# A change to a kernel

A Trainium2 kernel in raw Bass. Each change is traced through the code before it is run; then its result is given, and at the end why.

## The inputs

From the reference program:

~~~python
D_MODEL = 1024
BATCH = 1
SEQ = 512
DEPTH = 2
DEC_BATCH = 1
DEC_SEQ = 64
PAST_LEN = 128
CHUNK = 64
N_PAR_LAYERS = (DEPTH + 1) // 2
N_GM_LAYERS = DEPTH // 2
POOL_WINDOWS = (2, 4, 8, 16)
POOL_GROUPS = 4
POOL_GROUP_DIM = D_MODEL // 8
POOL_WIDTH = POOL_GROUPS * POOL_GROUP_DIM
POOL_STATE = max(POOL_WINDOWS) - 1
N_HEADS = 8
HEAD_DIM = D_MODEL // 16
N_KV_HEADS = 4
Q_PER_KV = N_HEADS // N_KV_HEADS
ATT_WIDTH = N_HEADS * HEAD_DIM
N_IDX_HEADS = 8
IDX_DIM = 64
TOPK_MAX = 256
Q_BLOCK = 128
ROPE_THETA = 500000.0
MIX_WIDTH = POOL_WIDTH + ATT_WIDTH
GM_CHUNK = 128
GM_HALF = D_MODEL
GM_GROUPS = 8
GM_GROUP_DIM = GM_HALF // GM_GROUPS
N_EXPERT_GROUPS = 4
EXPERTS_PER_GROUP = 8
N_EXPERTS = N_EXPERT_GROUPS * EXPERTS_PER_GROUP
TOPK_IN_GROUP = 2
D_EXPERT = D_MODEL // 4
MOE_BLOCK = 128
RMS_EPS = 1e-6
LN_EPS = 1e-5
kernel_name = "hybrid_pool_dsa_gmlp_hmoe_stream_step"
~~~

The reference program's inputs, by name, type and shape:

~~~text
x_prompt: float32 [1, 512, 1024]
x_sample: float32 [1, 64, 1024]
cache_k: float32 [1, 1, 128, 4, 64]
cache_v: float32 [1, 1, 128, 4, 64]
cache_idx_k: float32 [1, 1, 128, 64]
state_pool: float32 [1, 1, 15, 512]
norm_mix: float32 [2, 1024]
norm_ffn: float32 [2, 1024]
norm_final: float32 [1024]
par_w_in: float32 [1, 1024, 2120]
par_pool_w: float32 [1, 4, 128, 128]
par_pool_scale: float32 [1, 512]
par_w_out: float32 [1, 1024, 1024]
gm_w_in: float32 [1, 1024, 2048]
gm_ln_g: float32 [1, 1024]
gm_ln_b: float32 [1, 1024]
gm_ws: float32 [1, 8, 128, 128]
gm_bs: float32 [1, 8, 128]
gm_w_out: float32 [1, 1024, 1024]
moe_router_group: float32 [2, 1024, 4]
moe_router_expert: float32 [2, 1024, 32]
moe_w_gate: float32 [2, 32, 1024, 256]
moe_w_up: float32 [2, 32, 1024, 256]
moe_w_down: float32 [2, 32, 256, 1024]
~~~

## The kernel

This version passes the check below. Parts that the changes do not touch are left out, as marked.

~~~python
from contextlib import ExitStack
import numpy as np
import concourse.bass as bass
from concourse import mybir
F32 = mybir.dt.float32
F32R = mybir.dt.float32r
BF16 = mybir.dt.bfloat16
I32 = mybir.dt.int32
U32 = mybir.dt.uint32
ALU = mybir.AluOpType
ACT = mybir.ActivationFunctionType
AX = mybir.AxisListType
P = 128
D = 1024
C = D // P
TP, TS = 512, 64
T = TP + TS
PAST = 128
ROWS = [P] * (TP // P) + [TS]
T0 = [P * j for j in range(len(ROWS))]
NT = len(ROWS)
PW_ = 512
NG = 4
HIST = 15
NH, NKV, HD = 8, 4, 64
NIH = 8
QKV = 1608
QC = QKV // 4
OQ, OK_, OV, OQI, OKI, OWI = 0, 512, 768, 1024, 1536, 1600
NE, EG, NGRP = 32, 8, 4
FE = 256
BLK = 64
# ... lines 33 to 39 stand in the diff
NEG_SEL = -3.4e38
NEG = -1.0e30
LINE = HIST + TP + HIST + TS
XP0, XS0 = HIST, HIST + TP + HIST
HALF = T // 2
SCALE = HD ** -0.5
CON = {}
# ... lines 47 to 53 left out
def constants():
    con = np.zeros((P, NCON), np.float32)
    def put(name, a):
        lo, hi = CON[name]
# ... lines 58 to 81 left out
def build(nc, a, out):
    es = ExitStack()
    with es:
        sb = lambda name, shape, dt=F32: es.enter_context(nc.sbuf_tensor(name, shape, dt))
        sem = lambda name: es.enter_context(nc.semaphore(name))
        ps = [es.enter_context(nc.psum_tensor(f"bank{i}", [P, 512], F32)) for i in range(8)]
# ... lines 88 to 93 left out
        hT = sb("hT", [P, C, T])
        ring_at = place()
        ring = sb("ring", [P, 24576])
        mid = sb("mid", [P, 7168])
        dw_at = place()
        dw = sb("dw", [P, 2, C, 512])
# ... lines 100 to 103 left out
        pscale = sb("pscale", [P, NG])
# ... lines 105 to 107 left out
        cell = sb("cell", [1, 6])
        tab = sb("tab", [P, NPB, 2], I32)
        m8 = sb("m8", [P, 8])
        gates = sb("gates", [P, NT, 2])
        gix = sb("gix", [P, 2, 2], I32)
        six = sb("six", [P, 2, 2], I32)
        ovf = sb("ovf", [P, NOV + 2], I32)
        def c_(name, n=None):
            lo, hi = CON[name]
# ... lines 117 to 128 left out
        pool_out = rl.rearrange("p a n -> p (a n)").rearrange("p (a n) -> p a n", a=2)
        sm = cut(ring, 1024).rearrange("p (a n) -> p a n", a=2)
        pr = cut(ring, 1024).rearrange("p (a n) -> p a n", a=2)
        pT = cut(ring, 1024).rearrange("p (a n) -> p a n", a=2)
        kdc = pT.rearrange("p a n -> p (a n)")[:, 0:640].rearrange("p (a n) -> p a n", a=5)
        kd = cut(ring, 1024).rearrange("p (b a n) -> p b a n", b=2, a=4)
        at[0] = 8192
        R = cut(ring, NT * QKV).rearrange("p (j n) -> p j n", j=NT)
# ... lines 137 to 141 left out
        kic = cut(ring, 64)
# ... lines 143 to 148 left out
        wsr = ring[:, 20480:21504].rearrange("p (g n) -> p g n", g=8)
# ... lines 150 to 154 left out
        ckr = mid[:, 2048:2304]
        dT = mid[:, 0:4 * T].rearrange("p (g t) -> p g t", g=NG)
        line = mid[:, 2304:2304 + NG * LINE].rearrange("p (g t) -> p g t", g=NG)
# ... lines 158 to 211 left out
        s_con, s_small, s_xl = sem("con_loaded"), sem("small_loaded"), [sem(f"x_loaded{j}") for j in range(NT)]
        s_cache, s_gain, s_wr = sem("cache_loaded"), sem("gain_loaded"), sem("router_loaded")
        s_dw, s_dwf = [sem(f"dense_loaded{b}") for b in range(2)], sem("dense_used")
        s_pwl, s_gml = sem("pool_w_loaded"), sem("gmlp_small_loaded")
        s_ssq, s_h, s_tp, s_ht = sem("squares"), sem("rows_normed"), sem("rows_turned"), sem("hT_written")
# ... lines 217 to 220 left out
        s_res = sem("residual_added")
        s_pps, s_pev = sem("proj_done"), sem("proj_copied")
        s_dup, s_rope, s_tt, s_te = sem("keys_doubled"), sem("roped"), sem("heads_turned"), sem("heads_copied")
        s_is, s_ie, s_ia, s_mb = sem("index_scores"), sem("index_relu"), sem("index_added"), sem("mask_made")
        s_m0, s_pz = sem("mask0_made"), sem("line_zeroed")
        s_s, s_sm, s_nm, s_ex = sem("scores"), sem("scores_masked"), sem("neg_max"), sem("exp_done")
        s_pr, s_ptp, s_pte = sem("probs"), sem("probs_turned"), sem("probsT_copied")
        s_pv, s_oe = sem("pv_done"), sem("heads_out")
        s_pc, s_dt, s_yp, s_ype = sem("pool_chain"), sem("pool_diff"), sem("pool_y"), sem("pool_y_copied")
        s_pot, s_poe = sem("pool_state_turned"), sem("pool_state_copied")
# ... lines 231 to 237 left out
        s_wst, s_wsm, s_gps, s_gev = sem("ws_turned"), sem("ws_masked"), sem("gm_in_done"), sem("gelu_done")
# ... lines 239 to 243 left out
        s_xg = [[sem(f"gathered{l}{b}") for b in range(2)] for l in L2]
        s_sc = [[sem(f"scattered{l}{b}") for b in range(2)] for l in L2]
# ... lines 246 to 250 left out
        s_cry, o_cry = ([sem(f"{n}{l}") for l in L2] for n in ("carried", "ov_carried"))
        o_wgu, o_wd, o_xg, o_t, o_te, o_gu = ([sem(f"ov_{n}{l}") for l in L2] for n in
                                              ("gate_up_loaded", "down_loaded", "gathered", "turned", "xT", "gate_up"))
# ... lines 254 to 269 stand in the diff
        @block.sync
        def _(sp):
            def dense(q):
                if q >= 2:
                    sp.wait_ge(s_dwf, q - 1)
                if q < 4:
                    lo = PW_ + order(q)
                    src = a["par_w_in"][0, :, lo:lo + QC].rearrange("(p c) n -> p c n", c=C)
                elif q == 4:
                    src = a["par_w_in"][0, :, 0:PW_].rearrange("(p c) n -> p c n", c=C)
                elif q < 7:
                    src = a["par_w_out"][0, :, (q - 5) * 512:(q - 4) * 512].rearrange("(c p) n -> p c n", c=C)
                elif q < 11:
                    lo = [1024, 1536, 0, 512][q - 7]
                    src = a["gm_w_in"][0, :, lo:lo + 512].rearrange("(p c) n -> p c n", c=C)
                else:
                    src = a["gm_w_out"][0, :, (q - 11) * 512:(q - 10) * 512].rearrange("(p c) n -> p c n", c=C)
                sp.dma_start(dw[:, q % 2, :, 0:src.shape[2]], src).then_inc(s_dw[q % 2], 16)
            def load_gain(n):
                src = [a["norm_mix"][0], a["norm_ffn"][0], a["norm_mix"][1], a["norm_ffn"][1], a["norm_final"]][n]
                if n:
                    sp.wait_ge(s_h, NT * n)
                sp.dma_start(gain[:, :], src.partition_broadcast(P)).then_inc(s_gain, 16)
            def load_router(l):
                if l:
                    sp.wait_ge(s_lg, 1)
                sp.dma_start(wr[:, :, 0:4], a["moe_router_group"][l].rearrange("(p c) n -> p c n", c=C)).then_inc(s_wr, 16)
                sp.dma_start(wr[:, :, 4:36], a["moe_router_expert"][l].rearrange("(p c) n -> p c n", c=C)).then_inc(s_wr, 16)
            def gate_ups(l, e0, dst, signal, ks=(0, 1)):
                for k in ks:
                    for lo, w in ((0, "moe_w_gate"), (FE, "moe_w_up")):
                        sp.dma_start(dst[:, k, :, lo:lo + FE], a[w][l, bass.ds(e0 + k, 1)]
                                     .rearrange("e (p c) n -> p (e c) n", c=C)).then_inc(signal, 16)
            def downs(l, e0, dst, signal):
                for k in range(2):
                    sp.dma_start(dst[:, k], a["moe_w_down"][l, bass.ds(e0 + k, 1)]
                                 .rearrange("e (p c) n -> p (e c) n", c=2)).then_inc(signal, 16)
            def store_rows(n, l):
                for j in range(NT):
                    sp.wait_ge(s_h, NT * n + j + 1)
                    sp.dma_start(h_rows[l][T0[j]:T0[j] + ROWS[j], :], row(n, j)[0:ROWS[j], :]).then_inc(s_hst[j % 2], 16)
            def experts(l):
# ... lines 312 to 334 left out
                with sp.If(npairs > 0):
                    with sp.Fori(0, npairs) as m:
                        sp.wait_ge(o_d[l], m + 1)
                        es_ = [sp.value_load(ovf[0:1, bass.ds(2 * m + k, 1)], min_val=0, max_val=NE - 1) for k in range(2)]
                        for k, e in enumerate(es_):
                            for lo, w in ((0, "moe_w_gate"), (FE, "moe_w_up")):
                                sp.dma_start(wgu[1][:, k, :, lo:lo + FE], a[w][l, bass.ds(e, 1)]
                                             .rearrange("e (p c) n -> p (e c) n", c=C)).then_inc(o_wgu[l], 16)
# ... lines 343 to 350 left out
            def combine(l):
                sp.wait_ge(s_moe[l], 1)
                for j in range(NT):
# ... lines 354 to 369 stand in the diff
            load_router(0)
            sp.wait_ge(s_ssq, NT)
            sp.dma_start(pw[:, :, :], a["par_pool_w"][0].rearrange("g c d -> c g d")).then_inc(s_pwl, 16)
            load_gain(1)
            for q in range(2, 7):
                dense(q)
            sp.wait_ge(s_rope, 2 * NT)
            for o, lo, w in ((2, OK_, 256), (3, OV, 256), (4, OKI, 64)):
                dst = out[o][0, 0] if o == 4 else out[o][0, 0].rearrange("t h d -> t (h d)")
                sp.dma_start(dst.rearrange("(j p) n -> p j n", p=P), R[:, 0:4, lo:lo + w]).then_inc(s_kvo, 16)
                dst = out[o + 4][0, 0] if o == 4 else out[o + 4][0, 0].rearrange("t h d -> t (h d)")
                sp.dma_start(dst, R[0:TS, 4, lo:lo + w]).then_inc(s_kvo, 16)
            sp.wait_ge(s_poe, 1)
            for k in range(2):
                sp.dma_start(out[5 + 4 * k][0, 0], pool_out[0:HIST, k, :]).then_inc(s_poo, 16)
            sp.wait_ge(s_kvo, 16 * 6)
            sp.wait_ge(s_poo, 16 * 2)
            sp.wait_ge(s_pv, NU)
# ... lines 388 to 396 left out
            for b in range(2):
                sp.dma_start(*((lng, a["gm_ln_g"][0].partition_broadcast(P)) if b else
                               (lnb, a["gm_ln_b"][0].partition_broadcast(P)))).then_inc(s_gml, 16)
            sp.dma_start(wsr, a["gm_ws"][0].rearrange("g t s -> t g s")).then_inc(s_gml, 16)
# ... lines 401 to 403 left out
            sp.wait_ge(s_res, 15)
# ... lines 405 to 407 left out
            sp.dma_start(out[10][0, 0], v[0:TS, 4, :]).then_inc(s_gvo, 16)
# ... lines 409 to 430 left out
        def _(pool):
# ... lines 432 to 439 left out
            pool.memset(line[:, :, 0:HIST], 0.0).then_inc(s_pz, 1)
            link(pool.memset(index[:, 0, 0:P], 0.0))
            pool.memset(index[0:64, 0, 64:P], NEG).then_inc(s_m0, 1)
            pool.wait_ge(s_pev, NPROJ)
            pool.wait_ge(s_pz, 1)
            pool.wait_ge(s_te, 1)
            for g in range(NG):
# ... lines 447 to 453 left out
                pool.tensor_tensor(dst[:, XP0:XP0 + 16], src[:, XP0:XP0 + 16], c_("rcnt", NG)[:, g, :], ALU.mult)
                link(pool.tensor_scalar(dst[:, XP0 + 16:LINE], src[:, XP0 + 16:LINE], 1.0 / w, None, ALU.mult))
                pool.tensor_tensor(dT[:, g, 0:TP], dst[:, XP0:XP0 + TP], line[:, g, XP0:XP0 + TP], ALU.subtract)
                link(pool.tensor_tensor(dT[:, g, TP:T], dst[:, XS0:LINE], line[:, g, XS0:LINE], ALU.subtract))
                pool.nop().then_inc(s_dt, 1)
            def carry(signal, to, before):
                pool.wait_ge(signal, before)
                pool.tensor_tensor(cell[:, to:to + 1], cell[:, 4:5], cell[:, 5:6], ALU.add).then_inc(signal, 1)
# ... lines 462 to 473 stand in the diff
                take_index(six[:, b, :], l, i, n)
                pool.indirect_dma_start(y_rows[l], bass.IndirectOffsetOnAxis(ap=six[:, b, 1:2], axis=0), yb[:, b, :], None,
                                        bounds_check=2 * T - 1, oob_is_err=False).then_inc(s_sc[l][b], 16)
            def weights_low(q):
                for k in range(2):
                    pool.wait_ge(s_hi, 2 * (q - 7) + k + 1)
                    part = dw[:, q % 2, 4 * k:4 * k + 4, :]
# ... lines 481 to 486 left out
            for l in range(2):
# ... lines 488 to 491 left out
                gather(l, 0, 0, 0)
                gather(l, 1, 1, 1)
                def step(i, b):
                    gather(l, i + 2, b, 2 * i + 2, i + 1)
                    scatter(l, i, b, 2 * i + 3)
# ... lines 497 to 525 stand in the diff
                    for j in range(NT):
                        hT_low(j, s_ht, 2 * NT)
                    for q in range(8, 12):
# ... lines 529 to 533 left out
        def _(act):
            def copy(dst, src):
                return act.activation(dst, src, ACT.Copy)
            def split(q):
                act.wait_ge(s_dw[q % 2], 16 * (q // 2 + 1))
                if q in (8, 9):
                    act.wait_ge(s_res, 15)
                elif q > 9:
                    act.wait_ge(s_dwf, q - 1)
                for k in range(2):
                    copy(high[q - 7][:, 4 * k:4 * k + 4, :], dw[:, q % 2, 4 * k:4 * k + 4, :]).then_inc(s_hi, 1)
            def turned(j, parts):
# ... lines 546 to 550 left out
            def norm(n):
                def square(j):
                    if n == 0:
                        act.wait_ge(s_xl[j], 16)
                    else:
                        act.wait_ge(s_res, [0, 10, 15, 25, 30][n] - NT + j + 1)
                    act.activation(junk[0:ROWS[j], :], x[0:ROWS[j], j, :], ACT.Square, scale=D ** -0.5,
                                   accum_out=st[0:ROWS[j], j:j + 1]).then_inc(s_ssq, 1)
                    act.wait_ge(s_ssq, NT * n + j + 1)
                    act.activation(st[0:ROWS[j], 5 + j:6 + j], st[0:ROWS[j], j:j + 1], ACT.Sqrt, bias=eps[0:ROWS[j], 0:1]).then_inc(s_rs, 1)
                def hT_copy(j):
                    act.wait_ge(s_tp, NT * n + j + 1)
                    turned(j, n == 2).then_inc(s_ht, 1)
                square(0)
                for j in range(NT):
                    if j + 1 < NT:
                        square(j + 1)
                    if n < 4:
                        hT_copy(j)
            act.wait_ge(s_eps, 2)
            norm(0)
            for task in tasks:
                if task[0] == "proj":
# ... lines 574 to 580 stand in the diff
                    act.wait_ge(s_pps, n + 1)
                    acc = ps[4 + n % 4]
                    if m % 2 == 0:
                        copy(line[:, g, XP0:XP0 + HALF], acc[:, 0:HALF]).then_inc(s_pev, 1)
                    else:
                        copy(line[:, g, XP0 + HALF:XP0 + TP], acc[:, 0:TP - HALF])
                        copy(line[:, g, XS0:LINE], acc[:, TP - HALF:HALF]).then_inc(s_pev, 1)
                elif task[0] == "turn":
# ... lines 589 to 592 left out
                    if i == 0:
                        copy(kiTs[:, 0:PAST], b0[:, 0, :])
                        copy(line[:, :, XS0 - HIST:XS0], ps[0][:, 128:192].rearrange("p (g n) -> p g n", g=4)[:, :, 0:HIST])
                        copy(kTs[:, :, 0:PAST], b1).then_inc(s_te, 1)
                    elif i < 6:
# ... lines 598 to 600 left out
                        copy(dst, b1[:, 0, 0:ROWS[j]]).then_inc(s_te, 1)
                    else:
# ... lines 603 to 605 left out
                        copy(dst, b1[:, :, 0:ROWS[j]]).then_inc(s_te, 1)
# ... lines 607 to 614 left out
            def exp(u):
# ... lines 616 to 620 left out
                act.activation(pr[0:r, u % 2, 0:n], sm[0:r, u % 2, 0:n], ACT.Exp, bias=st[0:r, 10 + u % 2:11 + u % 2],
                               scale=SCALE, accum_out=st[0:r, 12 + u % 2:13 + u % 2]).then_inc(s_ex, 1)
            def probsT(u):
                b = u // NH
                act.wait_ge(s_ptp, u + 1)
                if u >= 2:
                    act.wait_ge(s_pv, u - 1)
                src, dst = (z.rearrange("p (c n) -> p c n", c=4) for z in (ps[u % 2][:, :], pT[:, u % 2, :]))
                if b < 4:
                    copy(dst[:, 0:b + 1, :], src[:, 0:b + 1, :]).then_inc(s_pte, 1)
                else:
                    copy(dst[:, 0, 0:TS], src[:, 0, 0:TS])
                    copy(dst[0:TS, 1, 0:TS], src[0:TS, 1, 0:TS]).then_inc(s_pte, 1)
            def heads(k):
# ... lines 635 to 640 stand in the diff
                    exp(u + 1)
# ... lines 642 to 658 stand in the diff
                act.activation(gsm[:, :, 1:2], gdf[:, :, 0:1], ACT.Exp).then_inc(s_ge, 1)
                def turned(i, b, first=False):
                    act.wait_ge(s_xt, i + 1 + PAIRS * l)
                    if not first:
                        act.wait_ge(s_gud, i - 1 + PAIRS * l)
                    for k in range(2):
                        ins = copy(xT[:, b, 4 * k:4 * k + 4, :], ps[k][:, :].rearrange("p (c t) -> p c t", c=4))
                    ins.then_inc(s_xte, 1)
                def rest(i, b, g, first=False, last=False):
# ... lines 668 to 674 left out
                    if not first:
                        act.wait_ge(s_sc[l][b], 16 * g)
                    copy(yb[:, b, 512:1024], ps[7][:, :]).then_inc(s_yea, 1)
# ... lines 678 to 686 left out
                npairs = act.value_load(ovf[0:1, NOV + 1:NOV + 2], min_val=0, max_val=NOV // 2)
                with act.If(npairs > 0):
                    with act.Fori(0, npairs) as m:
                        act.wait_ge(o_t[l], m + 1)
                        for k in range(2):
                            ins = copy(xT[:, 0, 4 * k:4 * k + 4, :], ps[k][:, :].rearrange("p (c t) -> p c t", c=4))
                        ins.then_inc(o_te[l], 1)
                        act.wait_ge(o_gu[l], m + 1)
                        act.activation(sg, ps[2][:, 0:FE], ACT.Silu).then_inc(o_sg[l], 1)
                        act.wait_ge(o_d[l], m + 2)
                        copy(yb[:, 0, 512:1024], ps[7][:, :]).then_inc(o_y[l], 1)
                with act.Else():
                    pass
            norm(1)
            experts(0)
            split(7)
            norm(2)
# ... lines 704 to 722 left out
            def gated(j):
                act.wait_ge(s_gt, j + 1)
                turned(j, True).then_inc(s_gte, 1)
# ... lines 726 to 741 left out
        def _(dve):
# ... lines 743 to 753 left out
            def norm(n, first=None):
                if first:
                    first(0)
                dve.wait_ge(s_gain, 16 * (n + 1))
                for j in range(NT):
                    r = ROWS[j]
                    if first and j + 1 < NT:
                        first(j + 1)
                    dve.wait_ge(s_rs, NT * n + j + 1)
                    inverse_root(r, st[0:r, j:j + 1], st[0:r, 5 + j:6 + j], 1e-6, st[0:r, 14 + j:15 + j])
                    if j >= 2 and n in (0, 2):
                        dve.wait_ge(s_tp, NT * n + j - 1)
                    dve.scalar_tensor_tensor(row(n, j)[0:r, :], x[0:r, j, :], st[0:r, 14 + j:15 + j], gain[0:r, :],
                                             ALU.mult, ALU.mult).then_inc(s_h, 1)
            def rope(j, lo, nh, dup, dst_n):
# ... lines 769 to 779 left out
                link(dve.tensor_tensor(x2, t[2], t[3], ALU.add))
                if j >= 2:
                    dve.wait_ge(s_tt, dst_n - 1)
                dve.tensor_copy(dup[0], dup[1]).then_inc(s_rope, 1)
# ... lines 784 to 796 stand in the diff
                                       R[0:ROWS[j], j, OKI:OKI + HD].unsqueeze(1).to_broadcast([ROWS[j], 2, HD])), j + 1)
            def index_add(b):
                r, n = ROWS[b], nkeys(b)
                acc = index[0:r, b, 0:n]
                for h in range(NIH):
                    u = IDX_TILES.index(b) * NIH + h
                    dve.wait_ge(s_ie, u + 1)
                    wi = R[0:r, b, OWI + h:OWI + h + 1]
                    if h == 0:
                        dve.tensor_scalar(acc, rl[0:r, u % 2, 0:n], wi, None, ALU.mult).then_inc(s_ia, 1)
                    else:
                        dve.scalar_tensor_tensor(acc, rl[0:r, u % 2, 0:n], wi, acc, ALU.mult, ALU.add).then_inc(s_ia, 1)
                    dve.wait_ge(s_ia, u + 1)
            def top_k(b):
                r, n = ROWS[b], nkeys(b)
                acc = index[0:r, b, 0:n]
# ... lines 813 to 817 left out
                dve.tensor_scalar(acc, acc, 0.5 * (NEG_SEL + NEG_ADM), NEG, ALU.is_gt, ALU.mult).then_inc(s_mb, 1)
# ... lines 819 to 821 left out
            for j in range(NT):
                dve.wait_ge(s_pev, 3 * NT + j + 1)
# ... lines 824 to 829 left out
            def masked(u):
# ... lines 831 to 839 left out
                dve.tensor_tensor_reduce(sm[0:r, u % 2, 0:n], ps[2 + u % 2][0:r, 0:n], index[0:r, b, 0:n], 1.0, -3.0e38,
                                         ALU.add, ALU.max, st[0:r, 20 + u % 2:21 + u % 2]).then_inc(s_sm, 1)
# ... lines 842 to 852 left out
            for u in range(NU):
                if u + 1 < NU:
                    masked(u + 1)
                normed(u)
            def dense_out(k):
                for n in range(2 * NT):
                    hf, j = n // NT, n % NT
# ... lines 860 to 866 stand in the diff
                link(dve.memset(lgp, NEG))
                link(dve.tensor_copy(ls, ps[4][:, 0:180].rearrange("p (j n) -> p j n", j=NT)))
                link(dve.tensor_copy(lgp[:, :, 0:4], ls[:, :, 0:4]))
# ... lines 870 to 873 left out
                link(dve.tensor_tensor(lem, bc("egrp"), igf.to_broadcast([P, NT, NE]), ALU.not_equal))
                link(dve.scalar_tensor_tensor(lem, lem, NEG, ls[:, :, 4:36], ALU.mult, ALU.add))
# ... lines 876 to 883 left out
                dve.tensor_tensor(mbf, oh[0], oh[1], ALU.add).then_inc(s_m, 1)
# ... lines 885 to 914 left out
                dve.tensor_scalar(tab[:, :, :], ps[5][:, 192:192 + 2 * NPB].rearrange("p (q v) -> p q v", v=2), float(OOB), None,
                                  ALU.add).then_inc(s_tabc, 1)
# ... lines 917 to 922 left out
                dve.tensor_scalar(ovf[:, NOV + 1:NOV + 2], ovf[:, NOV + 1:NOV + 2], 1, None, ALU.logical_shift_right).then_inc(s_ovf, 1)
# ... lines 924 to 929 left out
            def experts(l):
                def pair(i, b, g, first=False):
# ... lines 932 to 940 left out
                    if not first:
                        dve.wait_ge(s_sc[l][b], 16 * g)
# ... lines 943 to 949 left out
                npairs = dve.value_load(ovf[0:1, NOV + 1:NOV + 2], min_val=0, max_val=NOV // 2)
                with dve.If(npairs > 0):
                    with dve.Fori(0, npairs) as m:
                        dve.wait_ge(o_sg[l], m + 1)
                        dve.tensor_tensor(hh, sg, ps[2][:, FE:2 * FE], ALU.mult).then_inc(o_h[l], 1)
                        dve.wait_ge(o_ht[l], m + 1)
                        dve.tensor_copy(hhT[:, 0], ps[4][:, 0:256].rearrange("p (c n) -> p c n", c=2)).then_inc(o_hte[l], 1)
                        dve.wait_ge(o_d[l], m + 2)
                        dve.tensor_copy(yb[:, 0, 0:512], ps[6][:, :]).then_inc(o_y[l], 1)
                with dve.Else():
                    pass
            def combine(l, j):
                r = ROWS[j]
                dve.wait_ge(s_cl[j], 16 * (l + 1))
                link(dve.scalar_tensor_tensor(x[0:r, j, :], cb[0:r, j, 0, :], gates[0:r, j, 0:1], x[0:r, j, :],
                                              ALU.mult, ALU.add))
                dve.scalar_tensor_tensor(x[0:r, j, :], cb[0:r, j, 1, :], gates[0:r, j, 1:2], x[0:r, j, :],
                                         ALU.mult, ALU.add).then_inc(s_res, 1)
            def zero_logits(l):
                dve.wait_ge(s_res, 15 * l + 10)
# ... lines 970 to 976 left out
            dve.wait_ge(s_wst, 1)
# ... lines 978 to 981 left out
            dve.wait_ge(s_gml, 48)
            for j in range(NT):
# ... lines 984 to 994 left out
                dve.scalar_tensor_tensor(v[0:r, j, :], v[0:r, j, :], st[0:r, 51 + j:52 + j], lnb[0:r, :], ALU.mult, ALU.add).then_inc(s_ln, 1)
            def mix_out(j):
                r = ROWS[j]
                dve.wait_ge(s_mx, j + 1)
                if j == 0:
                    dve.wait_ge(s_small, 32)
# ... lines 1001 to 1026 left out
        def _(pe):
            def turn(dst, src, k):
                return pe.transpose(dst, src, ident[0:k, 0:k])
            def norm_turn(n, j):
                r = ROWS[j]
                pe.wait_ge(s_h, NT * n + j + 1)
                if j >= 2:
                    pe.wait_ge(s_ht, NT * n + j - 1)
                for c in range(C):
# ... lines 1036 to 1043 stand in the diff
                         for left, right in ((hTh, high[q - 7]), (hTh, dwl[:, q % 2]), (hTl, high[q - 7]))]
# ... lines 1045 to 1050 stand in the diff
                    pe.wait_ge(s_lo, 2 * (q - 6))
                pe.wait_ge(s_dw[q % 2], 16 * (q // 2 + 1))
            for task in tasks:
                if task[0] == "proj":
                    _, q, j = task
                    n, r = NT * q + j, ROWS[j]
                    if j == 0:
                        dense_ready(q)
# ... lines 1059 to 1068 stand in the diff
                elif task[0] == "pool":
                    m = task[1]
                    n, g = 20 + m, m // 2
                    if m == 0:
                        dense_ready(4)
                    pe.wait_ge(s_pev, n - 3)
                    for c in range(C):
                        ins = pe.matmul(ps[4 + n % 4][:, 0:HALF], dw[:, 0, c, g * P:(g + 1) * P],
                                        hT[:, c, (m % 2) * HALF:(m % 2 + 1) * HALF], start=(c == 0), stop=(c == C - 1))
                    ins.then_inc(s_pps, 1)
                    if m == 7:
                        pe.wait_ge(s_pps, n + 1)
                        pe.nop().then_inc(s_dwf, 1)
                elif task[0] == "turn":
# ... lines 1083 to 1085 left out
                    if i == 0:
                        pe.wait_ge(s_ht, NT)
                        pe.wait_ge(s_dup, 1)
# ... lines 1089 to 1107 left out
                else:
# ... lines 1109 to 1114 left out
                    lo = 64 * (h % 2)
                    keys = kiTs if b == 4 else kiT
                    pe.matmul(ps[2 + u % 2][0:ROWS[b], 0:nkeys(b)], qiT[lo:lo + 64, h // 2, T0[b]:T0[b] + ROWS[b]],
                              keys[lo:lo + 64, 0:nkeys(b)], start=True, stop=True).then_inc(s_is, 1)
            def scores(u):
                b, h = u // NH, u % NH
                if u >= 2:
                    pe.wait_ge(s_sm, u - 1)
                else:
                    pe.wait_ge(s_ie, 4 * NIH)
                    pe.wait_ge(s_te, 11)
                lo, g = 64 * (h % 2), h // 2
                keys = kTs if b == 4 else kT
                pe.matmul(ps[2 + u % 2][0:ROWS[b], 0:nkeys(b)], qT[lo:lo + 64, g, T0[b]:T0[b] + ROWS[b]],
                          keys[lo:lo + 64, g, 0:nkeys(b)], start=True, stop=True).then_inc(s_s, 1)
            def chunks(b):
                if b == 4:
                    return [(P, vc[:, :]), (TS, R[0:TS, 4, OV:OV + 256])]
                return [(P, R[:, c, OV:OV + 256]) for c in range(b + 1)]
            def probs_turn(u):
                b = u // NH
                r = ROWS[b]
                pe.wait_ge(s_pr, u + 1)
                if u >= 2:
                    pe.wait_ge(s_pte, u - 1)
# ... lines 1140 to 1172 stand in the diff
                else:
# ... lines 1174 to 1179 stand in the diff
                    q, r = 5 + 6 * k + hf, ROWS[j]
                    if j == 0:
                        dense_ready(q)
# ... lines 1183 to 1194 stand in the diff
                        pe.nop().then_inc(s_dwf, 1)
            def route(l):
                n = 2 * l + 1
                pe.wait_ge(s_wr, 32 * (l + 1))
                for j in range(NT + 1):
                    if j < NT:
                        norm_turn(n, j)
                    if j:
                        i, r = j - 1, ROWS[j - 1]
                        pe.wait_ge(s_ht, NT * n + i + 1)
# ... lines 1205 to 1228 left out
            def experts(l):
# ... lines 1230 to 1250 left out
                def turned(i, b, g, first=False):
                    pe.wait_ge(s_xg[l][b], 16 * g)
# ... lines 1253 to 1287 left out
                with pe.If(npairs > 0):
                    with pe.Fori(0, npairs) as m:
                        pe.wait_ge(o_xg[l], 16 * m + 16)
                        turn_rows(0).then_inc(o_t[l], 1)
# ... lines 1292 to 1297 left out
                        pe.wait_ge(o_wd[l], 32 * m + 32)
                        down(0).then_inc(o_d[l], 1)
                with pe.Else():
# ... lines 1301 to 1320 stand in the diff
                if j == 0:
                    dense_ready(q)
                if n >= 4:
# ... lines 1324 to 1326 left out
                split_product(ps[4 + n % 4][0:r, :], q, j).then_inc(s_gps, 1)
# ... lines 1328 to 1341 left out
            def gated_turn(j):
# ... lines 1343 to 1346 left out
                    pe.wait_ge(s_gte, j - 1)
                for c in range(C):
                    ins = turn(ps[2 * (j % 2) + c // 4][:, (c % 4) * P:(c % 4) * P + r], v[0:r, j, c:D:C], r)
# ... lines 1350 to 1355 stand in the diff
            gm_in(3 * NT)
            for j in range(NT):
                if j + 1 < NT:
# ... lines 1359 to 1382 left out
~~~

## The check

Each version is built for the chip and then run in the instruction-level simulator with its race detector on. The run must end, and the outputs must be finite and agree with the reference within bounds. A version can fail by a data race, a semaphore race, a deadlock, NaN or inf, wrong values, a read of memory that it has not written, or a refusal by the build. The simulator fills memory that was never written with NaN and refuses most reads of bytes that still belong to an earlier tile.

## Change 1, to the kernel above

~~~diff
--- before.py
+++ after.py
@@ -33,7 +33,7 @@
 PAIRS = NE * BLK // P
 MAIN = NE * BLK
 NOV = 18
-NPB = PAIRS + NOV // 2
+NPB = PAIRS + NOV // 2 + 1
 OOB = 1 << 15
 TK_P, TK_S = 128, 48
 NEG_ADM = -3.0e38
@@ -254,16 +254,18 @@
         o_sg, o_h, o_ht, o_hte, o_d, o_y, o_sc = ([sem(f"ov_{n}{l}") for l in L2] for n in
                                                   ("silu", "hidden", "hid_turned", "hiddenT", "down", "y", "scattered"))
         IDX_TILES = [1, 2, 3, 4]
-        tasks = [("turn", 0)]
-        tasks += [("proj", q, j) for q in (0, 1) for j in range(NT)]
+        tasks = [("proj", 0, 0), ("proj", 0, 1), ("turn", 0)] + [("proj", 0, j) for j in range(2, NT)]
+        tasks += [("proj", 1, j) for j in range(NT)]
         tasks += [("proj", 2, 0)] + [("turn", 1 + j) for j in range(NT)]
         idx = lambda b: [("index", (b - 1) * NIH + h) for h in range(NIH)]
         tasks += idx(1) + [("proj", 2, 1), ("proj", 2, 2)] + idx(2) + [("proj", 2, 3), ("proj", 2, 4), ("proj", 3, 0)]
         tasks += idx(3) + [("proj", 3, j) for j in range(1, NT)] + [("pool", m) for m in range(4)]
         tasks += [("turn", 6 + j) for j in range(NT)] + idx(4) + [("pool", m) for m in range(4, 8)]
         NPROJ = 28
+        out_bank = lambda k, n: ps[4 + (n + (0 if k else 2)) % 4]
         nkeys = lambda b: PAST + TS if b == 4 else P * (b + 1)
         NU = NT * NH
+        POOL_U = 22
         def order(q):
             return (3 - q) * QC
         block = es.enter_context(nc.Block())
@@ -354,16 +356,17 @@
                     sp.dma_start(cb[0:ROWS[j], j], y_rows[l][2 * T0[j]:2 * (T0[j] + ROWS[j]), :]
                                  .rearrange("(p k) n -> p k n", k=2)).then_inc(s_cl[j], 16)
             sp.dma_start(x[:, 0, :], a["x_prompt"][0, 0:P, :]).then_inc(s_xl[0], 16)
+            load_gain(0)
             sp.dma_start(con[:, :], a["con"]).then_inc(s_con, 16)
-            load_gain(0)
-            for j in range(1, 4):
+            sp.dma_start(x[:, 1, :], a["x_prompt"][0, P:2 * P, :]).then_inc(s_xl[1], 16)
+            dense(0)
+            for j in range(2, 4):
                 sp.dma_start(x[:, j, :], a["x_prompt"][0, P * j:P * j + P, :]).then_inc(s_xl[j], 16)
             sp.dma_start(x[0:TS, 4, :], a["x_sample"][0]).then_inc(s_xl[4], 16)
             sp.dma_start(kic, a["cache_idx_k"][0, 0]).then_inc(s_cache, 16)
             sp.dma_start(ckr, a["cache_k"][0, 0].rearrange("s h d -> s (h d)")).then_inc(s_cache, 16)
             sp.dma_start(vc, a["cache_v"][0, 0].rearrange("s h d -> s (h d)")).then_inc(s_cache, 16)
             sp.dma_start(sp15[:, :], a["state_pool"][0, 0]).then_inc(s_cache, 16)
-            dense(0)
             dense(1)
             sp.dma_start(pscale[:, :], a["par_pool_scale"][0].rearrange("(g p) -> p g", p=P), allow_slow_non_contiguous=True).then_inc(s_small, 16)
             sp.dma_start(gbias[:, :], a["gm_bs"][0].rearrange("g t -> t g"), allow_slow_non_contiguous=True).then_inc(s_small, 16)
@@ -462,12 +465,12 @@
             def take_index(dst, l, i, n):
                 pool.tensor_copy(dst, tab[:, bass.ds(i, 1), :].rearrange("p a v -> p (a v)")).then_inc(s_cry[l], 1)
                 carry(s_cry[l], 2 * l, 2 * n + 1)
-            def gather(l, i, b, n, turned=None):
+            def gather(l, i, b, n, turned=None, signal=None):
                 if turned is not None:
                     pool.wait_ge(s_xt, turned + PAIRS * l)
                 take_index(gix[:, b, :], l, i, n)
                 pool.indirect_dma_start(xg[:, b, :], None, h_rows[l], bass.IndirectOffsetOnAxis(ap=gix[:, b, 0:1], axis=0),
-                                        bounds_check=T - 1, oob_is_err=False).then_inc(s_xg[l][b], 16)
+                                        bounds_check=T - 1, oob_is_err=False).then_inc(signal or s_xg[l][b], 16)
             def scatter(l, i, b, n):
                 pool.wait_ge(s_yea, i + 1 + PAIRS * l)
                 pool.wait_ge(s_yed, i + 1 + PAIRS * l)
@@ -497,29 +500,34 @@
                 with pool.Fori(0, PAIRS // 2 - 1) as r:
                     step(2 * r, 0)
                     step(2 * r + 1, 1)
-                scatter(l, PAIRS - 2, 0, 2 * PAIRS - 2)
-                scatter(l, PAIRS - 1, 1, 2 * PAIRS - 1)
+                gather(l, PAIRS, 0, 2 * PAIRS - 2, PAIRS - 1, o_xg[l])
+                scatter(l, PAIRS - 2, 0, 2 * PAIRS - 1)
+                scatter(l, PAIRS - 1, 1, 2 * PAIRS)
                 pool.wait_ge(s_ovf, l + 1)
                 npairs = pool.value_load(ovf[0:1, NOV + 1:NOV + 2], min_val=0, max_val=NOV // 2)
                 with pool.If(npairs > 0):
                     with pool.Fori(0, npairs) as m:
-                        pool.tensor_copy(gix[:, 0, :], tab[:, bass.ds(m + PAIRS, 1), :].rearrange("p a v -> p (a v)")).then_inc(o_cry[l], 1)
-                        carry(o_cry[l], 2 * l + 1, 6 * m + 1)
+                        pool.wait_ge(o_t[l], m + 1)
+                        pool.tensor_tensor(cell[:, 2 * l + 1:2 * l + 2], cell[:, 4:5], cell[:, 5:6], ALU.add).then_inc(o_cry[l], 1)
+                        pool.tensor_copy(gix[:, 0, :], tab[:, bass.ds(m + PAIRS + 1, 1), :].rearrange("p a v -> p (a v)")).then_inc(o_cry[l], 1)
+                        carry(o_cry[l], 2 * l + 1, 7 * m + 2)
                         pool.indirect_dma_start(xg[:, 0, :], None, h_rows[l], bass.IndirectOffsetOnAxis(ap=gix[:, 0, 0:1], axis=0),
                                                 bounds_check=T - 1, oob_is_err=False).then_inc(o_xg[l], 16)
                         pool.wait_ge(o_y[l], 2 * m + 2)
                         pool.wait_ge(s_sc[l][0], 16 * PAIRS // 2)
-                        carry(o_cry[l], 2 * l + 1, 6 * m + 2)
+                        carry(o_cry[l], 2 * l + 1, 7 * m + 3)
                         pool.tensor_copy(six[:, 0, :], tab[:, bass.ds(m + PAIRS, 1), :].rearrange("p a v -> p (a v)")).then_inc(o_cry[l], 1)
-                        carry(o_cry[l], 2 * l + 1, 6 * m + 4)
+                        carry(o_cry[l], 2 * l + 1, 7 * m + 5)
                         pool.indirect_dma_start(y_rows[l], bass.IndirectOffsetOnAxis(ap=six[:, 0, 1:2], axis=0), yb[:, 0, :], None,
                                                 bounds_check=2 * T - 1, oob_is_err=False).then_inc(o_sc[l], 16)
                         pool.wait_ge(o_sc[l], 16 * m + 16)
-                        carry(o_cry[l], 2 * l + 1, 6 * m + 5)
+                        pool.wait_ge(o_xg[l], 16 * m + 32)
+                        carry(o_cry[l], 2 * l + 1, 7 * m + 6)
                 with pool.Else():
                     pass
                 for b in range(2):
                     pool.wait_ge(s_sc[l][b], 16 * PAIRS // 2)
+                pool.wait_ge(o_xg[l], 16)
                 pool.nop().then_inc(s_moe[l], 1)
                 if l == 0:
                     weights_low(7)
@@ -574,7 +582,12 @@
                     _, q, j = task
                     n = NT * q + j
                     act.wait_ge(s_pps, n + 1)
-                    copy(R[0:ROWS[j], j, order(q):order(q) + QC], ps[4 + n % 4][0:ROWS[j], 0:QC]).then_inc(s_pev, 1)
+                    if ROWS[j] == P:
+                        copy(R[:, j, order(q):order(q) + QC], ps[4 + n % 4][:, 0:QC]).then_inc(s_pev, 1)
+                    else:
+                        h = QC // 2
+                        copy(R[0:TS, j, order(q):order(q) + h], ps[4 + n % 4][0:TS, 0:h])
+                        copy(R[0:TS, j, order(q) + h:order(q) + QC], ps[4 + n % 4][TS:P, 0:h]).then_inc(s_pev, 1)
                 elif task[0] == "pool":
                     m = task[1]
                     g, n = m // 2, 20 + m
@@ -635,6 +648,17 @@
                 b, g = k // NKV, k % NKV
                 act.wait_ge(s_pv, 2 * k + 2)
                 copy(hT[:, 4 + g, T0[b]:T0[b] + ROWS[b]], ps[4 + k % 2][:, 0:ROWS[b]]).then_inc(s_oe, 1)
+            def pool_state():
+                act.wait_ge(s_pot, 1)
+                for k in range(2):
+                    ins = copy(pool_out[0:HIST, k, :], ps[6 + k][0:HIST, :])
+                ins.then_inc(s_poe, 1)
+                act.wait_ge(s_small, 32)
+            def pool_map(m):
+                act.wait_ge(s_yp, m + 1)
+                g = m // 2
+                act.activation(hT[:, g, (m % 2) * HALF:(m % 2 + 1) * HALF], ps[6 + m % 2][:, 0:HALF], ACT.Copy,
+                               scale=pscale[:, g:g + 1]).then_inc(s_ype, 1)
             exp(0)
             for u in range(NU):
                 if u + 1 < NU:
@@ -642,17 +666,11 @@
                 probsT(u)
                 if u % 2 == 0 and u:
                     heads(u // 2 - 1)
+                if u == POOL_U + 1:
+                    pool_state()
+                elif POOL_U + 1 < u <= POOL_U + 9:
+                    pool_map(u - POOL_U - 2)
             heads(NU // 2 - 1)
-            act.wait_ge(s_pot, 1)
-            for k in range(2):
-                ins = copy(pool_out[0:HIST, k, :], ps[6 + k][0:HIST, :])
-            ins.then_inc(s_poe, 1)
-            act.wait_ge(s_small, 32)
-            for m in range(8):
-                act.wait_ge(s_yp, m + 1)
-                g = m // 2
-                act.activation(hT[:, g, (m % 2) * HALF:(m % 2 + 1) * HALF], ps[6 + m % 2][:, 0:HALF], ACT.Copy,
-                               scale=pscale[:, g:g + 1]).then_inc(s_ype, 1)
             def experts(l):
                 act.wait_ge(s_nrm4, l + 1)
                 act.activation(gex[:, :, :], ls[:, :, 0:4], ACT.Exp)
@@ -784,13 +802,15 @@
             dve.wait_ge(s_con, 16)
             dve.tensor_copy(cbf[:, 0, :], c_("upper"))
             dve.tensor_copy(cbf[:, 1, :], c_("ones")).then_inc(s_bf, 1)
-            dve.wait_ge(s_cache, 64)
-            dve.tensor_copy(kdc[:, 0, :].rearrange("p (b n) -> p b n", b=2), kic.unsqueeze(1).to_broadcast([P, 2, HD]))
-            for g in range(NKV):
-                ins = dve.tensor_copy(kdc[:, 1 + g, :].rearrange("p (b n) -> p b n", b=2),
-                                      ckr[:, g * HD:(g + 1) * HD].unsqueeze(1).to_broadcast([P, 2, HD]))
-            ins.then_inc(s_dup, 1)
-            norm(0)
+            def double_cached(j):
+                if j == 3:
+                    dve.wait_ge(s_cache, 64)
+                    dve.tensor_copy(kdc[:, 0, :].rearrange("p (b n) -> p b n", b=2), kic.unsqueeze(1).to_broadcast([P, 2, HD]))
+                    for g in range(NKV):
+                        ins = dve.tensor_copy(kdc[:, 1 + g, :].rearrange("p (b n) -> p b n", b=2),
+                                              ckr[:, g * HD:(g + 1) * HD].unsqueeze(1).to_broadcast([P, 2, HD]))
+                    ins.then_inc(s_dup, 1)
+            norm(0, double_cached)
             for j in range(NT):
                 dve.wait_ge(s_pev, NT + j + 1)
                 rope(j, OQI, NIH + 1, (kdi[0:ROWS[j], j % 2, :].rearrange("p (b n) -> p b n", b=2),
@@ -860,7 +880,11 @@
                     r = ROWS[j]
                     dve.wait_ge(s_ops, 10 * k + n + 1)
                     xs = x[0:r, j, hf * 512:hf * 512 + 512]
-                    dve.tensor_tensor(xs, xs, ps[4 + n % 4][0:r, :], ALU.add).then_inc(s_res, 1)
+                    if k or r == P:
+                        dve.tensor_tensor(xs, xs, out_bank(k, n)[0:r, :], ALU.add).then_inc(s_res, 1)
+                    else:
+                        dve.tensor_tensor(xs[:, 0:256], xs[:, 0:256], out_bank(k, n)[0:r, 0:256], ALU.add)
+                        dve.tensor_tensor(xs[:, 256:512], xs[:, 256:512], out_bank(k, n)[r:P, 0:256], ALU.add).then_inc(s_res, 1)
             def route(l):
                 bc = lambda name: c_(name)[:, 0:NE].unsqueeze(1).to_broadcast([P, NT, NE])
                 dve.wait_ge(s_lg, l + 1)
@@ -1036,8 +1060,8 @@
                     ins = turn(ps[2 * (j % 2) + c // 4][:, (c % 4) * P:(c % 4) * P + r], row(n, j)[0:r, c:D:C], r)
                 ins.then_inc(s_tp, 1)
             pe.wait_ge(s_con, 16)
-            for j in range(NT):
-                norm_turn(0, j)
+            norm_turn(0, 0)
+            norm_turn(0, 1)
             def split_product(acc, q, j):
                 cols = slice(T0[j], T0[j] + ROWS[j])
                 steps = [(c, left, right) for c in range(C)
@@ -1045,6 +1069,17 @@
                 for n, (c, left, right) in enumerate(steps):
                     ins = pe.matmul(acc, left[:, c, cols], right[:, c, :],
                                     start=(n == 0), stop=(n == len(steps) - 1))
+                return ins
+            def plain_product(bank, q, j, w):
+                r = ROWS[j]
+                for c in range(C):
+                    lhs = hT[:, c, T0[j]:T0[j] + r]
+                    if r == P:
+                        ins = pe.matmul(bank[:, 0:w], lhs, dw[:, q % 2, c, 0:w], start=(c == 0), stop=(c == C - 1))
+                        continue
+                    for k in range(2):
+                        ins = pe.matmul(bank[64 * k:64 * k + 64, 0:w // 2], lhs, dw[:, q % 2, c, k * w // 2:(k + 1) * w // 2],
+                                        start=(c == 0), stop=(c == C - 1))
                 return ins
             def dense_ready(q):
                 if q >= 7:
@@ -1059,10 +1094,10 @@
                     pe.wait_ge(s_ht, j + 1)
                     if n >= 4:
                         pe.wait_ge(s_pev, n - 3)
-                    for c in range(C):
-                        ins = pe.matmul(ps[4 + n % 4][0:r, 0:QC], hT[:, c, T0[j]:T0[j] + r], dw[:, q % 2, c, 0:QC],
-                                        start=(c == 0), stop=(c == C - 1))
-                    ins.then_inc(s_pps, 1)
+                    plain_product(ps[4 + n % 4], q, j, QC).then_inc(s_pps, 1)
+                    if q == 0 and j < 2:
+                        for i in ((2,), (3, 4))[j]:
+                            norm_turn(0, i)
                     if j == NT - 1:
                         pe.wait_ge(s_pps, n + 1)
                         pe.nop().then_inc(s_dwf, 1)
@@ -1140,33 +1175,28 @@
                 for c, (k, _) in enumerate(chunks(b)):
                     ins = turn(ps[u % 2][0:k, c * P:c * P + r], pr[0:r, u % 2, c * P:c * P + k], r)
                 ins.then_inc(s_ptp, 1)
-            def values(u):
-                b, h = u // NH, u % NH
-                r, k2, lo = ROWS[b], u // 2, 64 * (h % 2)
-                pe.wait_ge(s_pte, u + 1)
+            def values(k2):
+                b, g = k2 // NKV, k2 % NKV
+                r = ROWS[b]
+                pe.wait_ge(s_pte, 2 * k2 + 2)
                 if k2 >= 2:
                     pe.wait_ge(s_oe, k2 - 1)
                 else:
                     pe.wait_ge(s_pev, NPROJ)
                 ch = chunks(b)
-                g = h // 2
                 for c, (k, vals) in enumerate(ch):
-                    ins = pe.matmul(ps[4 + k2 % 2][lo:lo + 64, 0:r], vals[:, g * HD:(g + 1) * HD],
-                                    pT[0:k, u % 2, c * P:c * P + r], start=(c == 0), stop=(c == len(ch) - 1))
-                ins.then_inc(s_pv, 1)
-            scores(0)
-            scores(1)
-            for u in range(NU):
-                probs_turn(u)
-                if u + 2 < NU:
-                    scores(u + 2)
-                values(u)
-            for g in range(NG):
-                turn(ps[6][0:HIST, g * P:(g + 1) * P], line[:, g, XP0 + TP - HIST:XP0 + TP], P)
-                ins = turn(ps[7][0:HIST, g * P:(g + 1) * P], line[:, g, LINE - HIST:LINE], P)
-            ins.then_inc(s_pot, 1)
-            pe.wait_ge(s_pwl, 16)
-            for m in range(8):
+                    for i in range(2):
+                        ins = pe.matmul(ps[4 + k2 % 2][64 * i:64 * i + 64, 0:r], vals[:, g * HD:(g + 1) * HD],
+                                        pT[0:k, i, c * P:c * P + r], start=(c == 0), stop=(c == len(ch) - 1))
+                        if c == len(ch) - 1:
+                            ins.then_inc(s_pv, 1)
+            def pool_state():
+                for g in range(NG):
+                    turn(ps[6][0:HIST, g * P:(g + 1) * P], line[:, g, XP0 + TP - HIST:XP0 + TP], P)
+                    ins = turn(ps[7][0:HIST, g * P:(g + 1) * P], line[:, g, LINE - HIST:LINE], P)
+                ins.then_inc(s_pot, 1)
+                pe.wait_ge(s_pwl, 16)
+            def pool_map(m):
                 pe.wait_ge(s_dt, m // 2 + 1)
                 if m < 2:
                     pe.wait_ge(s_poe, 1)
@@ -1174,6 +1204,18 @@
                     pe.wait_ge(s_ype, m - 1)
                 pe.matmul(ps[6 + m % 2][:, 0:HALF], pw[:, m // 2, :], dT[:, m // 2, (m % 2) * HALF:(m % 2 + 1) * HALF],
                           start=True, stop=True).then_inc(s_yp, 1)
+            scores(0)
+            scores(1)
+            for u in range(NU):
+                probs_turn(u)
+                if u + 2 < NU:
+                    scores(u + 2)
+                if u % 2:
+                    values(u // 2)
+                if u == POOL_U:
+                    pool_state()
+                elif POOL_U < u <= POOL_U + 8:
+                    pool_map(u - POOL_U - 1)
             def dense_out(k, ready):
                 for n in range(2 * NT):
                     hf, j = n // NT, n % NT
@@ -1183,12 +1225,8 @@
                     ready(n, j)
                     if n >= 4:
                         pe.wait_ge(s_res, 15 * k + n - 3)
-                    if k:
-                        ins = split_product(ps[4 + n % 4][0:r, :], q, j)
-                    else:
-                        for c in range(C):
-                            ins = pe.matmul(ps[4 + n % 4][0:r, :], hT[:, c, T0[j]:T0[j] + r], dw[:, q % 2, c, :],
-                                            start=(c == 0), stop=(c == C - 1))
+                    acc = out_bank(k, n)
+                    ins = split_product(acc[0:r, :], q, j) if k else plain_product(acc, q, j, 512)
                     ins.then_inc(s_ops, 1)
                     if j == NT - 1:
                         pe.wait_ge(s_ops, 10 * k + n + 1)
@@ -1301,20 +1339,20 @@
                     pass
             def mixer_ready(n, j):
                 if n < NT:
-                    pe.wait_ge(s_oe, NKV * (j + 1))
+                    pe.wait_ge(s_oe, NKV * (j + 1) if n < 2 else NU // 2)
                 if n == 0:
                     pe.wait_ge(s_ype, 8)
-                    pe.wait_ge(s_oe, NU // 2)
             dense_out(0, mixer_ready)
             route(0)
             experts(0)
-            for j in range(NT):
-                norm_turn(2, j)
-            pe.wait_ge(s_gml, 48)
-            pe.wait_ge(s_ht, 3 * NT)
-            for g in range(8):
-                ins = turn(ps[g // 4][:, (g % 4) * P:(g % 4 + 1) * P], wsr[:, g, :], P)
-            ins.then_inc(s_wst, 1)
+            norm_turn(2, 0)
+            norm_turn(2, 1)
+            def ws_turn():
+                pe.wait_ge(s_gml, 48)
+                pe.wait_ge(s_ht, 3 * NT)
+                for g in range(8):
+                    ins = turn(ps[g // 4][:, (g % 4) * P:(g % 4 + 1) * P], wsr[:, g, :], P)
+                ins.then_inc(s_wst, 1)
             def gm_in(n):
                 q, j = 7 + n // NT, n % NT
                 r = ROWS[j]
@@ -1350,6 +1388,10 @@
                 ins.then_inc(s_gt, 1)
             for n in range(2 * NT):
                 gm_in(n)
+                if n + 2 < NT:
+                    norm_turn(2, n + 2)
+                elif n == NT - 1:
+                    ws_turn()
             for j in range(NT):
                 gm_in(2 * NT + j)
                 mix(j)
~~~

### Trace

1. Inventory, in diff order.
- `NPB` goes from 25 to 26 (`PAIRS` = 2048/128 = 16).
- The task list puts proj (0,0) and (0,1) before turn 0. `out_bank` and `POOL_U` = 22 are new.
- SP load order changes: gain and `dense(0)` come earlier.
- Pool gets a prefetch gather of table entry 16 on `o_xg`, with new counts on `s_cry` and `o_cry`.
- ACT copies the 64-row projection in two halves. ACT's pool state and map move inside the attention loop.
- DVE's cached-key doubling moves into `norm(0)`. Its residual add for 64 rows splits.
- PE interleaves first-norm turns with projections and adds `plain_product`. `values` becomes per pair, pool work enters the loop, and the `dense_out` banks rotate.
- `mixer_ready` is loosened, and the third norm's turns and `ws_turn` are spread through `gm_in`.

2. Table size. The prefetch uses entry 16. Overflow trip m gathers m+17, at most 8+17 = 25, which is the last of 26. The PSUM slice is 192:244, inside one bank. Entry 25 or unused entries hold `OOB` after `ALU.add`, so rows are skipped under `oob_is_err=False`. The constants that feed the slice are left out.

3. `s_cry` counts. `take_index` adds 2 per call and waits 2n+1. The loop ends with gather n=28 and scatter n=29 (i=13). The tail uses n=30, 31, 32, consecutive. The prefetch waits `s_xt` 15, so pair 14, the last user of `xg[:, 0]` and `gix[:, 0]`, has been turned.

4. `o_cry` counts. Trip m: tensor_tensor gives 7m+1, tensor_copy 7m+2, carry 7m+3, carry 7m+4, copy 7m+5, carry 7m+6, carry 7m+7. The waits 7m+2, +3, +5, +6 each match exactly. `o_xg`: prefetch gives 16, and PE trip m waits 16m+16. Pool refills only after `o_t` reaches m+1 and then waits 16m+32. With no overflow, the closing `pool.wait_ge(o_xg[l], 16)` drains the prefetch before `s_moe`. Does the added tensor_tensor rewrite a `cell` element while the previous trip's carry writes it? Both are Pool writes of the same value on one partition, hence one Q7 core, which the Trainium skill's GPSIMD page says takes each next instruction after its share of the last. Nobody reads that element. A small doubt about the detector stays, and only with two or more overflow trips.

5. Startup deadlock? PE: turns 0 and 1, proj(0,0) on ps[4] with `s_ht` 1, turn 2, proj(0,1), turns 3 and 4, turn 0. ACT does all of `norm(0)` first and needs only those turns; proj n=0..3 waits for no `s_pev`. proj(0,4) waits `s_pev` 1, which ACT reaches after `norm(0)`. The ACT task order is the same list. `double_cached(3)` runs before row 2's normalisation and waits `s_cache` 64, and SP issues those loads with no wait ahead. Turn 0 waits `s_ht` 5 and `s_dup` 1. `ckr` overlaps `dT` (mid 2048:2304), but Pool writes `dT` only after `s_te` 1, which follows turn 0. Closed.

6. `plain_product`, j=4, w=402. Two groups write partitions 0-63 and 64-127, 201 columns each, interleaved over c in one bank. Does one group's start destroy the other's partial sum? The Trainium skill's PSUM page clears bits per bank and written quadrants; the quadrants are disjoint. ACT reads columns 0:201 from both halves and writes R at order(q) and order(q)+201, total 402. For w=512, DVE adds 0:256 and 256:512, with one SBUF and one PSUM input, so the two-SBUF quadrant rule does not apply. ACT and PE see the increment on the second instruction of the same in-order queue.

7. `values(k2)` at odd u. k2=0: `s_pte` 2, then `s_pv` 1 and 2. ACT's `probsT(2)` waits `s_pv` 1, `probsT(3)` waits 2; the slot-0 group's last matmul gives the odd count, the slot-1 group's the even one. Before `values(k2)` PE needs `probsT(2k2+1)`, which needs `s_pv` 2k2, from the previous pair. `heads(k)` waits 2k+2, at ACT u=2k+2. `values(2)` at u=5 needs `s_oe` 1, given at ACT u=2. Last: k2=19 at u=39, final `s_pv` 40 = NU. No cycle.

8. Pool work in the loop. PE u=22 writes ps[6] and ps[7]; the last projection readers finished by `s_pev` NPROJ, awaited in `values(0)`. Attention uses ps[0] to ps[5]. PE u=23, map 0, waits `s_poe`, given at ACT u=23, whose needs (`scores(24)` at PE u=22, `probs_turn(23)` earlier in PE u=23) come first. Map m at PE u=23+m needs `s_ype` m-1 from ACT u=22+m; last m=7 at PE u=30, ACT u=31. `pool_out` shares `rl`: its readers are `index_add`. PE's `scores(0)` follows all 32 relus, but the placement of DVE's last `index_add` is left out; the in-order loop with mask use makes it earlier. hT chunks 0-3 were last read by projections, already drained.

9. `dense_out(0)`. n=0 goes to ps[6], n=1 to ps[7]: freed by `s_ype` 8. n=2 goes to ps[4], n=3 to ps[5]: `mixer_ready` waits `s_oe` 20 at n=2. n=0 and 1 need heads of blocks 0 and 1 only, `s_oe` 4 and 8. n=4 reuses ps[6] after `s_res` 1. n=9 uses ps[7], and `zero_logits` waits `s_res` 10 before the logits banks.

10. Third norm. gm_in(0), turn 2, gm_in(1), turn 3, gm_in(2), turn 4, gm_in(3), gm_in(4), `ws_turn`. Is a bank still being read, now that the `s_ht` 3NT wait is later? gm_in(0) follows turn (2,0), whose `s_h` wait puts DVE past the experts. Turns 2 to 4 pull `s_ht` along, so ACT is past ps[7] before gm_in(3). ACT's gelu starts only after all hT copies, whose turns precede gm_in(3); gm_in(4) needs gelu 1. `ws_turn` writes ps[0] and ps[1] after `s_ht` 15. The per-row low-half wait and the place of `v` against `wsr` are left out.

11. No fault follows from the printed lines. The riskiest access is the early pool write of ps[6], ps[7] and hT, closed by `pe.wait_ge(s_pev, NPROJ)` in `values(0)`. What remains is unseen: the `gm_in` waits and the `cell` rewrite. The forecast is a pass.

Verdict before the run: it passes the check (chance of passing: 75 in 100).

### Result

The version failed with a data race.

~~~text
RaceCondition: Single-core race (core 0)
WRITE(mid) without proper synchronization with prior op READ(mid) that updates scattered10 to 128, but this WRITE only waited on scattered10 >= 112. The prior op is SDMA packets on SWDGE queue 0 (qPoolDynamic) engines 0,1,2,3,4,5,6,7,8,9,10,11,12,13,14,15 (#64 on engine 0).
Prior Instruction I-1006 :  PL DMACopy out=[dt.float32@y_rows1_set:[[1024, 1152], [1, 1024]]] in=[dt.float32@mid_set+4096:[[7168, 128], [1, 1024]], dt.int32@six_set+1:[[4, 128], [1, 1]], R[Pool_val_1151_1004]] queue=qPoolDynamic mode=Copy oob_is_err=False cce_op=AluOpType.bypass single_packet=False ant_dge_precooked=False  update:S[scattered10]+=16
Current Instruction I-3811 : DVE TensorCopy wait:S[ov_down1]>=R[DVE_tmp_3808] out=[dt.float32@mid_set+4096:[[7168, 128], [1, 512]]] in=[dt.float32@bank6_set:[[512, 128], [1, 512]]]  update:S[ov_y1]++1
~~~

## Trying a fix

DVE's copy into `yb[:, 0, 0:512]` waited on `ov_down1`. The last main scatter from slot 0 raises `scattered10` to 128, and DVE had seen only 112. Formerly each overflow gather followed that scatter in the ring, so its write and `o_xg` proved the scatter's read done. The line `gather(l, PAIRS, 0, ...)` now precedes it. The same slip recurs: the refill for trip m+1 precedes scatter m, so that trip's writes to `yb` never see `o_sc`. ACT's half has both gaps. DVE and ACT need the final `s_sc[l][0]` and `o_sc` at 16m; waiting there, not at the gather, keeps the prefetch. The new `pool.tensor_tensor` likewise rewrites a `cell` element without the previous trip's `o_cry` count 7m, which the old chain waited for.

~~~diff
--- before.py
+++ after.py
@@ -508,4 +508,5 @@
                 with pool.If(npairs > 0):
                     with pool.Fori(0, npairs) as m:
+                        pool.wait_ge(o_cry[l], 7 * m)
                         pool.wait_ge(o_t[l], m + 1)
                         pool.tensor_tensor(cell[:, 2 * l + 1:2 * l + 2], cell[:, 4:5], cell[:, 5:6], ALU.add).then_inc(o_cry[l], 1)
@@ -712,4 +713,6 @@
                         act.wait_ge(o_gu[l], m + 1)
                         act.activation(sg, ps[2][:, 0:FE], ACT.Silu).then_inc(o_sg[l], 1)
+                        act.wait_ge(s_sc[l][0], 16 * PAIRS // 2)
+                        act.wait_ge(o_sc[l], 16 * m)
                         act.wait_ge(o_d[l], m + 2)
                         copy(yb[:, 0, 512:1024], ps[7][:, :]).then_inc(o_y[l], 1)
@@ -979,4 +982,6 @@
                         dve.wait_ge(o_ht[l], m + 1)
                         dve.tensor_copy(hhT[:, 0], ps[4][:, 0:256].rearrange("p (c n) -> p c n", c=2)).then_inc(o_hte[l], 1)
+                        dve.wait_ge(s_sc[l][0], 16 * PAIRS // 2)
+                        dve.wait_ge(o_sc[l], 16 * m)
                         dve.wait_ge(o_d[l], m + 2)
                         dve.tensor_copy(yb[:, 0, 0:512], ps[6][:, :]).then_inc(o_y[l], 1)
~~~

Both writers of `yb[:, 0]` now wait for every earlier scatter of that slot: 128 for the main pairs, 16m for the overflow trips. Scatter m follows both `o_y` increments, so it cannot disturb these waits, and no cycle forms. The `cell` wait counts exactly the previous trip. The new risks are a register wait for zero in trip 0 and another ordering in left-out overflow lines that leaned on the old gather position; both seem modest. Chance of passing: 83 in 100.

The patched version passed the check.

The run confirms that the race is gone under the check; the patched version was not run on a chip. The patch cures the fault and keeps the prefetch, but later-trip copies wait for the previous scatter. "never see `o_sc`" is too strong: trip m+1's refill follows the wait for scatter m-1, only scatter m is uncovered. No run tested the `o_sc` and `o_cry` waits alone; by step 4's same-core argument the latter may be unneeded.

## Why change 1 failed

The Trainium skill's DMA page gives the rule: on one queue of one engine, a later descriptor's completion means that earlier ones have finished reading, and nothing is ordered across engines. Before the change, each overflow gather stood behind the scatters that read `yb[:, 0]`, and PE waited for the gather's full count before the down product, so the chain protected the source.

A gather issued ahead of a scatter says nothing of that scatter's read. Pool's own `s_sc` wait follows `o_y`, so it comes after the writes it would have to precede. The DMA page's remedy is a wait for the full completion count. By that rule a chip could send overflow rows to pair 14's destinations; not run.

The trace in hindsight. Step 4's "With no overflow, the closing `pool.wait_ge(o_xg[l], 16)` drains the prefetch before `s_moe`" is true but not enough. The step counted `o_cry` and `o_xg` correctly, but for the prefetch it looked only at the gather's own completion and destination. It did not ask what the gather's old place, behind the scatters, had ordered. Step 3 checked `xg[:, 0]` and `gix[:, 0]` for the moved gather and left out `yb`.

The printed lines showed the hazard: `gather(l, PAIRS, 0, ...)` precedes `scatter(l, PAIRS - 2, 0, ...)`, and in the overflow loop the writes to `yb[:, 0]` follow a wait for `o_d[l]` and no wait for a scatter. The refill inside that loop stands ahead of its trip's scatter in the same way.

Step 11's "No fault follows from the printed lines" is therefore false, as are its list of what remains and the forecast of a pass, and its choice of the pool banks as the riskiest access missed this one. Step 4's doubt about `cell` is not the pair that the message names; the patched version adds a wait there too, which no run tested alone.

To carry over. When a DMA is moved ahead of others on the same queue, list which later writes relied on its completion to show that those earlier DMAs had finished reading their sources. Each such write then needs another ordering after those reads, such as a wait for the full completion count of the DMA that reads the bytes.
